# A change to a kernel

A Trainium2 kernel in raw Bass. Each change is traced through the code before it is run; then its result is given, and at the end why.

## The inputs

From the reference program:

~~~python
D_MODEL = 1024
BATCH = 1
SEQ = 512
DEPTH = 2
DEC_BATCH = 8
DEC_SEQ = 16
PAST_LEN = 128
CHUNK = 64
N_A = DEPTH // 2
N_B = DEPTH - N_A
GLA_HEADS = 4
GLA_DK = D_MODEL // 2 // GLA_HEADS
GLA_DV = D_MODEL // GLA_HEADS
GLA_RANK = 16
GLA_TAU = 16.0
GLA_BLOCK = 16
QK_W = GLA_HEADS * GLA_DK
V_W = GLA_HEADS * GLA_DV
GLA_IN = 2 * QK_W + 2 * V_W + GLA_RANK
ATT_HEADS = 16
ATT_KV_HEADS = 2
ATT_GROUP = ATT_HEADS // ATT_KV_HEADS
HEAD_DIM = D_MODEL // ATT_HEADS
KV_W = ATT_KV_HEADS * HEAD_DIM
WINDOW = 128
D_FF = 2816
CONV_W = 3
EPS = 1e-6
kernel_name = 'yoco_gla_swa_sink_convffn_stream_step'
_drawn_inputs = setup_inputs
def setup_inputs(seed: int = 0) -> dict:
    key = jax.random.key(seed)
    ks = jax.random.split(key, 32)
    f32 = jnp.float32
    def nrm(k, shape, scale=1.0):
        return jax.random.normal(k, shape, f32) * scale
    win_rows = min(WINDOW, PAST_LEN)
    return {
        'x_prompt': nrm(ks[0], (BATCH, SEQ, D_MODEL)),
        'x_sample': nrm(ks[1], (DEC_BATCH, DEC_SEQ, D_MODEL)),
        'state_gla': nrm(ks[2], (N_A, DEC_BATCH, GLA_HEADS, GLA_DK, GLA_DV)),
        'cache_k': nrm(ks[3], (DEC_BATCH, win_rows, ATT_KV_HEADS, HEAD_DIM)),
        'cache_v': nrm(ks[4], (DEC_BATCH, win_rows, ATT_KV_HEADS, HEAD_DIM)),
        'state_ffn_conv': nrm(ks[5], (DEPTH, DEC_BATCH, CONV_W - 1, 2 * D_FF)),
        'norm_mix': 1.0 + nrm(ks[6], (DEPTH, D_MODEL), 0.05),
        'norm_ffn': 1.0 + nrm(ks[7], (DEPTH, D_MODEL), 0.05),
        'norm_kv': 1.0 + nrm(ks[8], (D_MODEL,), 0.05),
        'norm_final': 1.0 + nrm(ks[9], (D_MODEL,), 0.05),
        'gla_w_in': nrm(ks[10], (N_A, D_MODEL, GLA_IN), D_MODEL ** -0.5),
        'gla_w_g2': nrm(ks[11], (N_A, GLA_RANK, QK_W), GLA_RANK ** -0.5),
        'gla_b_g2': nrm(ks[12], (N_A, QK_W), 0.1),
        'gla_g_onorm': 1.0 + nrm(ks[13], (N_A, GLA_DV), 0.05),
        'gla_w_out': nrm(ks[14], (N_A, V_W, D_MODEL), V_W ** -0.5),
        'w_kv': nrm(ks[15], (D_MODEL, 2 * KV_W), D_MODEL ** -0.5),
        'att_w_q': nrm(ks[16], (N_B, D_MODEL, ATT_HEADS * HEAD_DIM), D_MODEL ** -0.5),
        'att_sinks': nrm(ks[17], (N_B, ATT_HEADS), 1.0),
        'att_w_o': nrm(ks[18], (N_B, ATT_HEADS * HEAD_DIM, D_MODEL), (ATT_HEADS * HEAD_DIM) ** -0.5),
        'ffn_w_up': nrm(ks[19], (DEPTH, D_MODEL, 2 * D_FF), D_MODEL ** -0.5),
        'ffn_conv_w': nrm(ks[20], (DEPTH, CONV_W, 2 * D_FF), CONV_W ** -0.5),
        'ffn_conv_b': nrm(ks[21], (DEPTH, 2 * D_FF), 0.02),
        'ffn_w_down': nrm(ks[22], (DEPTH, D_FF, D_MODEL), D_FF ** -0.5),
    }
def setup_inputs(seed=0):
    import zlib
    import numpy as np
    out = dict(_drawn_inputs(seed))
    spreads = {}
    factors = {'att_sinks': 8.0, 'ffn_conv_b': 2.986}
    for name, (base, spread) in spreads.items():
        noise = np.random.default_rng([zlib.crc32(name.encode()), seed]).standard_normal(out[name].shape)
        drawn = base * np.exp(spread * noise) if base else spread * noise
        out[name] = __import__('jax').numpy.asarray(drawn.astype(out[name].dtype))
    for name, factor in factors.items():
        out[name] = (out[name] * factor).astype(out[name].dtype)
    return out
~~~

## The kernel

This version passes the check below. Parts that the changes do not touch are left out, as marked.

~~~python
from contextlib import ExitStack
import concourse.bass as bass
from concourse import mybir
ALU = mybir.AluOpType
ACT = mybir.ActivationFunctionType
AX = mybir.AxisListType
F32 = mybir.dt.float32
F32R = mybir.dt.float32r
BF16 = mybir.dt.bfloat16
D = 1024
SEQ = 512
NS, SL = 8, 16
T = SEQ + NS * SL
KT = D // 128
TT = T // 128
HALF = T // 2
# ... lines 17 to 21 left out
NIT = FT // 2
CW = SEQ + 2 + NS * (SL + 2)
CC = CW - 2
NH, HD, KVH, WIN, CH = 16, 64, 2, 128, 64
EPS = 1e-6
def build(nc, A, O):
    ctx = ExitStack()
    with ctx:
        top = [16512]
        def at(name, shape, dt, offset):
            return nc.alloc_sbuf_tensor_at(name, shape, dt, offset=offset)
# ... lines 33 to 43 left out
            top[0] += (n + 31) // 32 * 32
            return o
        def sem(name):
# ... lines 47 to 52 stand in the diff
        DRAW_AREA = top[0]
        DRAW = sb("d_raw", [128, 2, D])
        WH = sb("w_hi", [128, 4, KT, 128], F32R)
        WL = sb("w_lo", [128, 4, KT, 128], F32R)
        d_area = area(4 * 4 * D)
        DH = at("d_hi", [128, 2, D], F32R, d_area)
        DL = at("d_lo", [128, 2, D], F32R, d_area + 8 * D)
        e_area = area(12 * KT * T)
        ident = sb("ident", [128, 128])
        ones = sb("ones", [128, 128])
        RB = sb("rstd_cols", [128, T])
        RT = sb("rstd_rows", [128, TT])
# ... lines 65 to 77 left out
        SSH = sb("head_sq", [128, 20])
# ... lines 79 to 129 left out
        YHF = [at(f"gated_hi_last{j}", [128, T], F32R, fo[0] - size([128, 4, CC], F32) + 4 * CC * j) for j in range(2)]
        YLF = [at(f"gated_lo_last{j}", [128, T], F32R, fo[0] - size([128, 4, CC], F32) + 4 * CC * (2 + j)) for j in range(2)]
        Y = fb("gated", [128, 2, T])
        YH = fb("gated_hi", [128, 2, T], F32R)
        YL = fb("gated_lo", [128, 2, T], F32R)
        TLC = fb("tail_cols", [128, NIT, 4, 18])
# ... lines 136 to 153 left out
        NFB = at("norm_final_rows", [128, D], F32, xs_area + 4 * KT * T)
        FSQ = at("final_squares", [128, D], F32, e_area + 12 * KT * T - 8 * T)
        YO = at("y_rows", [128, TT, D], F32, xs_area)
        PS = ctx.enter_context(nc.psum_tensor("ps", [128, 8, 512], F32))
# ... lines 158 to 164 left out
        full = sem("full")
        free = sem("free")
# ... lines 167 to 170 left out
        dlo = sem("dlo")
# ... lines 172 to 175 left out
        rt_sq = sem("rt_sq")
        rstd = sem("rstd")
# ... lines 178 to 218 left out
        yl = sem("yl")
        st_c = sem("st_c")
        tl_g = sem("tl_g")
        s_str = sem("s_str")
        s_tout = sem("s_tout")
        ysq = sem("ysq")
# ... lines 225 to 232 left out
        s_cache = sem("s_cache")
        s_vs = sem("s_vs")
# ... lines 235 to 240 stand in the diff
        a_sc = sem("a_sc")
        a_chain = sem("a_chain")
# ... lines 243 to 252 left out
        T_GL, T_KQ, T_VR, T_WO = 0, 2, 10, 26
        T_F = [34, 96]
# ... lines 255 to 266 left out
        FFN_UNITS = 6 + 12 * (NIT - 1) + 2 + KT
        U_KV = U_WO + KT + FFN_UNITS
# ... lines 269 to 275 stand in the diff
        RC = [0, 2, 3, 5, 6]
        STATS_READ = [0, U_GL + 2, U_F[0] + 3, U_Q + 1]
        GO = [TT - 1] + list(range(TT - 1))
# ... lines 279 to 290 left out
        def unit(u, n=HALF):
# ... lines 292 to 296 left out
        def round_tile(act, n0, i=0, inc=1):
            p0 = n0 // 2
            act.wait_ge(s_raw[p0 % 2], 16 * (p0 // 2 + 1) + 16 * i)
            half = (n0 % 2) * 128
            act.activation(WH[:, n0 % 4, :, :], WRAW[:, p0 % 2, :, half:half + 128],
                           ACT.Copy).then_inc(hi_done, inc)
        def rest_tile(v, n0, i=0, inc=1):
            p0 = n0 // 2
            half = (n0 % 2) * 128
# ... lines 306 to 321 stand in the diff
                    mm.then_inc(x_free, 1)
            mm.then_inc(full, 1)
        def fm_half(pe, n0, u0, f):
            for k in range(KT):
                for a, (w, x) in enumerate(((WH, XH), (WH, XL), (WL, XH))):
                    mm = pe.matmul(PS[:, 2 * (u0 % 4) + f, 0:HALF], w[:, n0 % 4, k, :],
                                   x[:, k, f * HALF:(f + 1) * HALF],
                                   start=(k == 0 and a == 0), stop=(k == KT - 1 and a == 2))
            return mm
        def tm_unit(pe, n0, u0, groups, i=0, fresh=None, release=False):
            pe.wait_ge(lo_done, n0 + 2 + 4 * i)
            pe.wait_ge(free, u0 - 3 + 8 * i)
            for f, t in enumerate(groups):
                for k in range(KT):
                    if fresh is not None:
                        pe.wait_ge(xl_done, fresh + k + 1)
                    for a, (x, w) in enumerate(((XH, WH), (XH, WL), (XL, WH))):
                        mm = pe.matmul(PS[:, 2 * (u0 % 4) + f, 0:256], x[:, k, 128 * t:128 * t + 128],
                                       w[:, n0 % 4:n0 % 4 + 2, k, :],
                                       start=(k == 0 and a == 0), stop=(k == KT - 1 and a == 2))
                    if release and k < KT - 1:
                        mm.then_inc(x_free, 1)
            mm.then_inc(full, 2 if release else 1)
        def stat_cols(pe, u, norm):
            pe.wait_ge(ss_done, (KT + 1) * norm)
            pe.wait_ge(free, u - 3)
            for f in range(2):
                mm = pe.matmul(PS[:, 2 * (u % 4) + f, 0:HALF], ones[:, :], SS[:, f * HALF:(f + 1) * HALF],
# ... lines 350 to 357 left out
        def root_cols(act, u):
            act.wait_ge(full, u + 1)
            act.activation(halves(RB[:, :]), unit(u), ACT.Sqrt, bias=eps[:, 0:1], scale=1.0 / D).then_inc(rt_sq, 1)
# ... lines 361 to 363 left out
        SSF = sb("final_sums", [128, TT])
# ... lines 365 to 368 left out
        def invert(v, count):
            v.wait_ge(rt_sq, count + 1)
            v.reciprocal(RB[:, :], RB[:, :]).then_inc(rstd, 1)
        def round_x(act, k, vec):
            act.activation(XH[:, k, :], X[:, k, :], ACT.Copy, scale=NW[:, vec + k:vec + k + 1]).then_inc(xh_done, 1)
        def rest_x(v, k, vec, base):
            v.wait_ge(xh_done, base + k + 1)
            v.scalar_tensor_tensor(out=XL[:, k, :], in0=X[:, k, :], scalar=NW[:, vec + k:vec + k + 1],
                                   in1=f32(XH[:, k, :]), op0=ALU.mult, op1=ALU.subtract).then_inc(xl_done, 1)
        def square_x(act, k, norm, k2=None, i=0):
# ... lines 379 to 381 left out
            x = X[:, k, :] if k2 is None else X[:, bass.ds(k2, 1), :].rearrange("p a t -> p (a t)")
            act.activation(SQ[:, k % 2, :], x, ACT.Square).then_inc(sq_done, 1)
        def add_and_resplit(v, n0, u0, vec, base):
            for j in range(KT - 1):
                add_x(v, j, u0 + j)
                rest_tile(v, n0 + 4 + j)
            for k in range(KT - 1):
                rest_x(v, k, vec, base)
            add_x(v, KT - 1, u0 + KT - 1)
            rest_x(v, KT - 1, vec, base)
            rest_tile(v, n0 + 4 + KT - 1)
        def square_and_resplit(act, n0, u0, norm, vec):
            for j in range(KT - 1):
                act.wait_ge(full, u0 + j + 1)
                round_tile(act, n0 + 4 + j)
                act.wait_ge(free, u0 + j + 1)
                square_x(act, j, norm)
            for k in range(KT - 1):
                act.wait_ge(x_free, 2 * (KT - 1) * (n0 // T_AO) + k + 1)
# ... lines 401 to 404 left out
            round_tile(act, n0 + 4 + KT - 1)
# ... lines 406 to 408 left out
        def add_squares(pool, k, norm, i=0):
            n = (KT + 1) * (norm - 1) + k
            pool.wait_ge(sq_done, KT * (norm - 1) + k + 1 + 4 * i)
            pool.wait_ge(ss_done, n + 1 + 4 * i)
            pool.tensor_tensor(SS[:, :], SS[:, :], SQ[:, k % 2, :], ALU.add).then_inc(ss_done, 1)
# ... lines 414 to 431 stand in the diff
                for m, u in enumerate(us):
                    w = u0 + base + u
                    if m == 0:
                        pe.wait_ge(yl, 2 * (NIT * L + i0) + 2 + 2 * i)
                    pe.wait_ge(dlo, 4 * (NIT * L + i0) + m // 2 + 1 + 4 * i)
                    pe.wait_ge(free, w - 3 + 12 * i)
                    for k in range(2):
                        for a, (wt, y) in enumerate(((DH, YH), (DH, YL), (DL, YH))):
# ... lines 440 to 445 stand in the diff
                n = NIT * (L + 1)
                for ms, k in ((range(4), 0), (range(4), 1), (range(4, 8), None)):
                    for m in ms:
                        w = u0 + base + m
                        pe.wait_ge(yl, 2 * n - (1 if k == 0 else 0))
                        if k != 1:
                            pe.wait_ge(dlo, 4 * (n - 1) + m // 2 + 1)
                            pe.wait_ge(free, w - 3)
                        for kk in ([k] if k is not None else [0, 1]):
                            for a, (wt, y) in enumerate(((DH, YHF), (DH, YLF), (DL, YHF))):
                                for f in range(2):
                                    mm = pe.matmul(PS[:, 2 * (w % 4) + f, 0:HALF], wt[:, kk, 128 * m:128 * m + 128],
                                                   y[kk][:, f * HALF:(f + 1) * HALF],
# ... lines 459 to 473 stand in the diff
            pe.wait_ge(free, u0 - 3)
            for n in range(NIT):
                b = 2 * (u0 % 4) + n // 8
                pe.transpose(PS[:, b, 64 * (n % 8):64 * (n % 8) + 64], STR[:, n, :], ident[0:64, 0:64])
            for c in range(4):
                o = 64 * (NIT - 8) + 2 * FT * c
                mm = pe.transpose(PS[:, b, o:o + 2 * FT], CRAW[:, c, :], ident[0:2 * FT, 0:2 * FT])
            mm.then_inc(full, 1)
            step(0, 0, True)
# ... lines 483 to 497 stand in the diff
                w = u0 + u
                if first and j == 0:
                    invert(v, RC[NORM_F[L]])
                    v.wait_ge(rstd, RC[NORM_F[L]] + 1)
# ... lines 502 to 514 stand in the diff
                v.tensor_tensor(UB[:, j, SEQ + 2:CW].rearrange("p (s c) -> p s c", s=NS)[:, :, 2:2 + SL],
                                PS[:, b + 1, nb:HALF].rearrange("p (s c) -> p s c", s=NS),
                                RB[:, SEQ:T].rearrange("p (s c) -> p s c", s=NS), ALU.mult).then_inc(free, inc)
            def tile_col(j, i0, i):
                return (FT if j >= 2 else 0) + j % 2 + 2 * i0 + 2 * i
            def conv_taps(j, i0, i):
# ... lines 521 to 523 left out
                v.scalar_tensor_tensor(out=CB[:, j, :], in0=UB[:, j, 1:1 + CC], scalar=CWT[:, 1, bass.ds(c, 1)],
                                       in1=CB[:, j, :], op0=ALU.mult, op1=ALU.add).then_inc(conv, 1)
                v.wait_ge(conv, 2 * n + 1 + 8 * i)
                v.scalar_tensor_tensor(out=CB[:, j, :], in0=UB[:, j, 2:2 + CC], scalar=CWT[:, 2, bass.ds(c, 1)],
                                       in1=CB[:, j, :], op0=ALU.mult, op1=ALU.add).then_inc(conv, 1)
            def gate(j, i0, i):
# ... lines 530 to 532 left out
                v.tensor_tensor(Y[:, j, 0:SEQ], CB[:, j, 0:SEQ], CB[:, 2 + j, 0:SEQ], ALU.mult)
                a = CB[:, j, SEQ:CC].rearrange("p (s c) -> p s c", s=NS)[:, :, 2:2 + SL]
                b = CB[:, 2 + j, SEQ:CC].rearrange("p (s c) -> p s c", s=NS)[:, :, 2:2 + SL]
                v.tensor_tensor(Y[:, j, SEQ:T].rearrange("p (s c) -> p s c", s=NS), a, b, ALU.mult).then_inc(y_done, 1)
            def rest_y(j, i0, i):
                n = 2 * (NIT * L + i0) + j
                v.wait_ge(yh, n + 1 + 2 * i)
                hi, lo = (YHF[j], YLF[j]) if i0 == NIT - 1 else (YH[:, j, :], YL[:, j, :])
                v.tensor_tensor(lo[:, :] if i0 == NIT - 1 else lo, Y[:, j, :], f32(hi[:, :] if i0 == NIT - 1 else hi),
                                ALU.subtract).then_inc(yl, 1)
            def rest_down(c, i0, i):
                v.wait_ge(dhi, 4 * (NIT * L + i0) + c + 1 + 4 * i)
# ... lines 545 to 558 stand in the diff
                    evac(j, b + u, i, i0, False)
                    if ahead:
                        rest_tile(v, t0 + 4 * i0 + j + 4, i)
                    conv_taps(j, i0, i)
# ... lines 563 to 577 stand in the diff
            def first_step():
# ... lines 579 to 587 stand in the diff
            v.memset(UB[:, :, 0:2], 0.0)
            v.wait_ge(full, u0 + 1)
# ... lines 590 to 594 left out
            v.wait_ge(st_c, L + 1)
            first_step()
# ... lines 597 to 622 stand in the diff
                act.wait_ge(conv, 8 * (NIT * L + i0) + 2 * j + 2 + 8 * i)
                act.activation(CB[:, j, :], CB[:, j, :], ACT.Silu).then_inc(silu, 1)
            def round_y(j, i0, i):
                act.wait_ge(y_done, 2 * (NIT * L + i0) + j + 1 + 2 * i)
                hi = YHF[j][:, :] if i0 == NIT - 1 else YH[:, j, :]
                act.activation(hi, Y[:, j, :], ACT.Copy).then_inc(yh, 1)
            def round_down(c, i0, i):
                act.activation(DH[:, :, 256 * c:256 * c + 256], DRAW[:, :, 256 * c:256 * c + 256],
# ... lines 631 to 642 stand in the diff
                        if j == 3 and not final:
                            round_y(0, i0, i)
                        tile_ahead(j, u0 + b + u)
                        tap0(j, i0, i, u0 + b + u)
                for j, u in zip((0, 1), gu):
                    w = u0 + b + u
                    if first and j == 0:
                        roots(act, u0 + 2)
                    tile_ahead(j, w)
                    if j == 1:
# ... lines 653 to 658 stand in the diff
                    round_y(1, i0, i)
# ... lines 660 to 667 stand in the diff
                    round_y(1, i0, i)
            step(0, 0, True)
# ... lines 670 to 676 stand in the diff
            for m in range(8 if nextnorm is not None else 0):
                square_x(act, m, nextnorm)
# ... lines 679 to 685 stand in the diff
                                   ones[:, 0:4].rearrange("p (a r) -> p a r", a=2), ALU.mult)
                pool.tensor_tensor(to[:, :, 2:18].rearrange("p a (s r) -> p a s r", s=NS),
                                   UB[:, a, SEQ + 2:CW].rearrange("p a (s c) -> p a s c", s=NS)[:, :, :, SL:SL + 2],
# ... lines 689 to 696 stand in the diff
            with pool.Fori(0, NIT - 2) as i:
                step(1, i)
# ... lines 699 to 705 left out
        def tail_stores(sp, L):
            sp.wait_ge(free, U_F[L] + FFN_UNITS)
            for j in range(4):
                tail_store(sp, L, j)
        def tail_store(sp, L, j):
            for o, r in ((O["conv_p"][L, 0], slice(18 * j, 18 * j + 2)),
                         (O["conv_s"][L].rearrange("s r c -> (s r) c"), slice(18 * j + 2, 18 * j + 18))):
                sp.dma_start(o.rearrange("r (h n two c) -> r h n two c", h=2, two=2, c=128)[:, j // 2, :, j % 2, :],
                             TLR[r, :, :]).then_inc(s_tout, 16)
        def ffn_sp(sp, L):
            t0 = T_F[L]
            def step(i0, i):
                for q in range(2):
                    p0 = t0 // 2 + 2 * i0 + q
# ... lines 720 to 724 left out
                if n:
                    sp.wait_ge(dlo, 4 * n + 4 * i)
# ... lines 727 to 780 left out
        def att_pe(pe):
# ... lines 782 to 905 left out
            for n in range(1, NATT + 3):
                if n < NATT:
                    scores(n)
                if n == NATT + 1:
                    pe.wait_ge(lo_done, T_AO + 1)
                    pe.wait_ge(a_ex, NATT - 1)
                    pe.wait_ge(a_ol, 2 * HALF // CH)
# ... lines 913 to 959 left out
        def att_dve(v):
            v.wait_ge(rt_sq, RC[2] + 1)
            v.reciprocal(RT[:, :], RT[:, :]).then_inc(rstd, 1)
            v.wait_ge(rstd, RC[2] + 1)
            for j, groups in enumerate(TMU):
                u = U_KV + j
                v.wait_ge(full, u + 1)
                if j == 1:
                    v.wait_ge(rt_sq, RC[2] + 2)
# ... lines 969 to 987 left out
            v.tensor_tensor(SKT[:, :], SKB[:, :], HB[:, :], ALU.mult).then_inc(sink_v, 1)
# ... lines 989 to 991 left out
            def maxima(n):
# ... lines 993 to 1004 left out
                v.tensor_reduce(m, sc, AX.X, ALU.max, negate=True).then_inc(a_chain, 1)
# ... lines 1006 to 1009 left out
            def normalise(n):
                b = n % 2
                v.wait_ge(a_ex, n + 1)
                v.tensor_tensor(ES[:, b, :], ES[:, b, :], SE[:, b, :], ALU.add).then_inc(a_sum, 1)
                v.wait_ge(a_sum, 2 * n + 1)
                v.reciprocal(ES[:, b, :], ES[:, b, :]).then_inc(a_sum, 1)
# ... lines 1016 to 1018 left out
                v.tensor_tensor(p, p, ES[:, b, :].rearrange("p (j k) -> p j k", k=1).to_broadcast([128, 4, w]), ALU.mult)                    .then_inc(a_p, 1)
# ... lines 1020 to 1031 left out
            v.reciprocal(RB[:, :], RB[:, :]).then_inc(rstd, 1)
            v.wait_ge(rstd, RC[2] + 2)
            for j in range(KT):
# ... lines 1035 to 1050 left out
                v.scalar_tensor_tensor(out=QF[:, j // 2, :, j % 2, :].rearrange("p (a c) q -> p a c q", a=2),
                                       in0=unit(u_q(j)).rearrange("p a (c q) -> p a c q", q=CH),
                                       scalar=HD ** -0.5, in1=RB[:, :].rearrange("p (a c q) -> p a c q", a=2, q=CH),
                                       op0=ALU.mult, op1=ALU.mult).then_inc(free, 1)
# ... lines 1055 to 1069 left out
        def att_act(act):
            load_table(act, ACT.Sqrt)
            act.wait_ge(s_stat, 1)
            act.activation(RT[:, :], PS[:, STAT_ROWS, 0:TT], ACT.Sqrt, bias=eps[:, 0:1], scale=1.0 / D).then_inc(rt_sq, 1)
# ... lines 1074 to 1077 left out
            mm.then_inc(rt_sq, 1)
# ... lines 1079 to 1090 left out
            def exponentials(n):
# ... lines 1092 to 1096 left out
                for j in range(4):
                    c, y = (j % 2, j // 2) if n < NPR else (j // 2, j % 2)
                    act.activation(probs(n, w * j, w), PS[:, score_bank(n) + c, w * y:w * y + w], ACT.Exp,
                                   bias=NM[:, b, j:j + 1], accum_out=ES[:, b, j:j + 1])
                act.activation(SE[:, b, :], SE[:, b, :], ACT.Exp).then_inc(a_ex, 1)
            def to_sbuf(n):
# ... lines 1103 to 1106 left out
                if key_parts(n)[0]:
                    act.activation(PTA[:, b, :], PS[:, prob_bank(0), :], ACT.Copy).then_inc(a_pt, 1)
                else:
                    act.activation(PTB[:, b, 0:256], PS[:, prob_bank(1), 0:256], ACT.Copy).then_inc(a_pt, 1)
            def round_out(n):
                act.wait_ge(a_o, n + 1)
                i_, oh, _ = heads_out(n)
                act.activation(oh, i_, ACT.Copy).then_inc(a_oh, 1)
            act.wait_ge(full, U_KC + 2)
            for n in range(NATT + 4):
# ... lines 1117 to 1119 left out
                    to_sbuf(n - 2)
                if n < NATT:
                    exponentials(n)
# ... lines 1123 to 1169 stand in the diff
        def vector_loads(act):
            vecs = ((0, A["norm_mix"].rearrange("l (k p) -> (l k) p", p=128)),
                    (16, A["norm_ffn"].rearrange("l (k p) -> (l k) p", p=128)),
# ... lines 1173 to 1178 left out
        def front_sp(sp):
# ... lines 1180 to 1193 left out
            sp.dma_start(XSP, X[:, :, :]).then_inc(s_spill, 16)
# ... lines 1195 to 1230 left out
            sp.dma_start(X[:, :, :], XSP).then_inc(s_xback, 16)
# ... lines 1232 to 1236 left out
        def front_pool(pool):
            pool.memset(ident[:, :], 0.0).then_inc(s_setup, 1)
# ... lines 1239 to 1271 left out
            for l, (v, ns, w) in enumerate(views):
                sup = w if l == 0 else 2 * w
                pool.affine_select(out=v, in_=v, compare_op=ALU.is_ge, fill=0.0, base=0,
                                   pattern=[[-sup, ns], [0, w]], channel_multiplier=1).then_inc(s_mask, 1)
# ... lines 1276 to 1279 left out
            for l, (v, ns, w) in list(enumerate(views))[1:]:
                pool.affine_select(out=v, in_=v, compare_op=ALU.is_ge, fill=0.0, base=w - 1,
                                   pattern=[[2 * w, ns], [0, w]], channel_multiplier=-1).then_inc(s_mask, 1)
# ... lines 1283 to 1300 left out
        def front_pe(pe):
            pe.wait_ge(s_setup, 7)
            pe.wait_ge(s_const, 16 * 6)
            pe.transpose(PS[:, 0, 0:NVEC], NRAW[:, :], ident[0:NVEC, 0:NVEC]).then_inc(full, 1)
# ... lines 1305 to 1324 left out
            for k in range(KT):
                if k + 3 < KT:
                    to_columns(k + 3)
                if k == KT - 1:
                    pe.wait_ge(free, U_X + 7)
                    pe.wait_ge(rstd, 2)
# ... lines 1331 to 1376 left out
        def front_dve(v):
# ... lines 1378 to 1381 left out
            for k in range(KT):
                x = x_columns(k)
                v.wait_ge(xh_done, k + 1)
                v.scalar_tensor_tensor(out=XL[:, k, :], in0=x, scalar=NW[:, V_MIX + k:V_MIX + k + 1],
                                       in1=f32(XH[:, k, :]), op0=ALU.mult, op1=ALU.subtract).then_inc(xl_done, 1)
                v.tensor_copy(X[:, k, :], x).then_inc(free, 1)
# ... lines 1388 to 1391 left out
                if k == 3:
                    v.tensor_reduce(EO[:, 0:1], EV[:, :], AX.X, ALU.add).then_inc(dve, 1)
                    v.wait_ge(dve, 1)
                    v.tensor_scalar(EO[:, 1:2], EO[:, 0:1], -1.0, 1.0, ALU.mult, ALU.add).then_inc(dve, 1)
                if k == 4:
                    v.wait_ge(xsq_done, 2 * TT)
                    v.tensor_tensor(RT[:, :], SSH[:, 0:TT], SSH[:, TT:2 * TT], ALU.add).then_inc(xsq_done, 1)
                    rest_tile(v, 2)
                if k == 5:
                    v.wait_ge(rt_sq, 1)
                    v.reciprocal(RT[:, :], RT[:, :]).then_inc(rstd, 1)
                    v.wait_ge(rstd, 1)
                    for t in range(TT):
                        mm = v.tensor_scalar(SS[:, 128 * t:128 * t + 128], ident[:, :], RT[:, t:t + 1], None, ALU.mult)
                    mm.then_inc(rstd, 1)
            rest_tile(v, 3)
            v.wait_ge(full, U_GL + 2)
            v.wait_ge(rt_sq, 2)
            v.tensor_tensor(halves(GLS[0:RANK, :]), PS[0:RANK, 2 * GL_SLOT:2 * GL_SLOT + 2, 0:HALF],
                            halves(RB[0:RANK, :]), ALU.mult).then_inc(free, 3)
# ... lines 1412 to 1492 left out
        def front_act(act):
            def squares(n):
# ... lines 1495 to 1498 left out
                act.activation(SQ[:, n % 2, 0:D // 2], XIN[:, t, D // 2 * f:D // 2 * f + D // 2], ACT.Square,
                               accum_out=SSH[:, n:n + 1]).then_inc(xsq_done, 1)
# ... lines 1501 to 1547 left out
            for n, (g, p) in enumerate(OT_PARTS):
# ... lines 1549 to 1552 left out
                for e in range(2):
                    i_, oh, _ = ot_views(g, p, e)
# ... lines 1555 to 1566 left out
        def vr_group(pe, m):
            n0 = T_VR + 2 * (m // TT)
            t = GO[m % TT]
            pe.wait_ge(lo_done, n0 + 2)
            if m >= 2:
                h, is_v, _ = group(m - 2)
# ... lines 1573 to 1663 left out
        def gla_sums(v, h):
# ... lines 1665 to 1668 left out
            v.tensor_tensor_scan(B16[:, :], M16[:, :], LA[:, h, :], 0.0, ALU.mult, ALU.add).then_inc(cum, 1)
            v.tensor_tensor_scan(B128[:, :], M128[:, :], LA[:, h, :], 0.0, ALU.mult, ALU.add).then_inc(cum, 1)
# ... lines 1671 to 1681 left out
        def gla_operands(v, h):
# ... lines 1683 to 1685 left out
            v.tensor_tensor(qd(s), qd(s), QK[:, H + h, :], ALU.mult).then_inc(prep, 1)
# ... lines 1687 to 1712 left out
        def pool_operands(pool, h):
# ... lines 1714 to 1716 left out
            pool.tensor_tensor(QI[:, s, :], QI[:, s, :], QK[:, H + h, 0:SEQ], ALU.mult).then_inc(prepp, 1)
# ... lines 1718 to 1762 left out
        def gla_dve(v):
            def mask(n):
# ... lines 1765 to 1768 left out
                if g == TT - 1:
                    v.tensor_tensor(AT[:, n % 2, :], PS[:, SC_B, 0:128], MASK[:, 0, :], ALU.mult).then_inc(att, 1)
# ... lines 1771 to 1778 left out
            def after(n):
# ... lines 1780 to 1785 left out
                v.tensor_tensor(r, PS[:, O_B, 0:DV], r, ALU.mult).then_inc(og, 1)
                for x in range(4 if j == 0 else 1):
# ... lines 1788 to 1801 left out
                    else:
                        v.wait_ge(st_done, cnt)
                        v.scalar_tensor_tensor(out=ST[:, :], in0=ST[:, :], scalar=DEC[:, h % 2, j - 1:j],
                                               in1=PS[:, b, 0:DV], op0=ALU.mult, op1=ALU.add).then_inc(st_done, 1)
# ... lines 1806 to 1829 left out
        def gla_act(act):
            def keys(n):
# ... lines 1832 to 1838 left out
                else:
                    act.activation(KTK[:, 2 * (n % 2), :], PS[:, TR_B, 0:128], ACT.Copy).then_inc(kt_done, 1)
# ... lines 1841 to 1878 left out
        def _(sp):
# ... lines 1880 to 1885 left out
        def _(pool):
# ... lines 1887 to 1898 left out
        def _(act):
# ... lines 1900 to 1905 left out
        def _(v):
            front_dve(v)
# ... lines 1908 to 1921 stand in the diff
OUTPUTS = (("y_p", (1, SEQ, D)), ("y_s", (NS, SL, D)), ("gla_p", (1, 1, H, DK, DV)), ("k_p", (1, WIN, KVH, HD)),
           ("v_p", (1, WIN, KVH, HD)), ("conv_p", (2, 1, 2, 2 * DFF)), ("gla_s", (1, NS, H, DK, DV)),
           ("k_s", (NS, WIN, KVH, HD)), ("v_s", (NS, WIN, KVH, HD)), ("conv_s", (2, NS, 2, 2 * DFF)))
def kernel(**inputs):
# ... lines 1926 to 1934 left out
    for i, (name, shape) in enumerate(OUTPUTS):
# ... lines 1936 to 1939 left out
~~~

## The check

Each version is built for the chip and then run in the instruction-level simulator with its race detector on. The run must end, and the outputs must be finite and agree with the reference within bounds. A version can fail by a data race, a semaphore race, a deadlock, NaN or inf, wrong values, a read of memory that it has not written, or a refusal by the build. The simulator fills memory that was never written with NaN and refuses most reads of bytes that still belong to an earlier tile.

## Change 1, to the kernel above

~~~diff
--- before.py
+++ after.py
@@ -47,6 +47,7 @@
             return ctx.enter_context(nc.semaphore(name))
         x_area, xs_area = area(4 * KT * T), area(8 * KT * T)
         X = at("x_res", [128, KT, T], F32, x_area)
+        XR = at("x_rows", [128, KT, TT, 128], F32, x_area)
         XH = at("x_hi", [128, KT, T], F32R, xs_area)
         XL = at("x_lo", [128, KT, T], F32R, xs_area + 4 * KT * T)
         WRAW = sb("w_raw", [128, 2, KT, 256])
@@ -235,6 +236,9 @@
         s_vn = sem("s_vn")
         s_nfb = sem("s_nfb")
         s_y = sem("s_y")
+        y_out = sem("y_out")
+        xr_full = sem("xr_full")
+        xr_free = sem("xr_free")
         azero = sem("azero")
         sink_v = sem("sink_v")
         qz = sem("qz")
@@ -269,7 +273,8 @@
         U_Q, U_KT, U_KC = U_KV + 4, U_KV + 8, U_KV + 10
         U_AO = U_KC + 6
         U_F = [U_WO + KT, U_AO + KT]
-        U_Y = U_F[1] + FFN_UNITS
+        ROW_UNITS = 9
+        U_LAST = U_F[1] + 6 + ROW_UNITS * (NIT - 2)
         XF = [KT, 4 * KT]
         XLF = [KT, 4 * KT]
         NORM_F = [1, 3]
@@ -306,16 +311,17 @@
             v.wait_ge(hi_done, n0 + 1 + 4 * i)
             v.tensor_tensor(WL[:, n0 % 4, :, :], WRAW[:, p0 % 2, :, half:half + 128],
                             f32(WH[:, n0 % 4, :, :]), ALU.subtract).then_inc(lo_done, inc)
-        def fm_tile(pe, n0, u0, i=0, wstep=4, ustep=4, fresh=None, release=False):
+        def fm_tile(pe, n0, u0, i=0, wstep=4, ustep=4, fresh=None, release=False, at=None):
+            slot, need = at or (u0 % 4, u0 - 3)
             pe.wait_ge(lo_done, n0 + 1 + wstep * i)
-            if u0 >= 4:
-                pe.wait_ge(free, u0 - 3 + ustep * i)
+            if need > 0:
+                pe.wait_ge(free, need + ustep * i)
             for k in range(KT):
                 if fresh is not None:
                     pe.wait_ge(xl_done, fresh + k + 1)
                 for a, (w, x) in enumerate(((WH, XH), (WH, XL), (WL, XH))):
                     for f in range(2):
-                        mm = pe.matmul(PS[:, 2 * (u0 % 4) + f, 0:HALF], w[:, n0 % 4, k, :],
+                        mm = pe.matmul(PS[:, 2 * slot + f, 0:HALF], w[:, n0 % 4, k, :],
                                        x[:, k, f * HALF:(f + 1) * HALF],
                                        start=(k == 0 and a == 0), stop=(k == KT - 1 and a == 2))
                 if release and k < KT - 1:
@@ -414,18 +420,33 @@
         def add_x(v, m, u0, i=0, ustep=12, inc=1):
             v.wait_ge(full, u0 + 1 + ustep * i)
             v.tensor_tensor(halves(X[:, m, :]), halves(X[:, m, :]), unit(u0), ALU.add).then_inc(free, inc)
-        def fu(i0):
-            return 0 if i0 == 0 else 6 + 12 * (i0 - 1)
-        def fpos(first, last=False):
-            if last:
-                return [0, 1], list(range(4, 12)), [2, 3]
-            return ([1, 3], None, [4, 5]) if first else ([0, 1], list(range(2, 10)), [10, 11])
+        def ups(L):
+            return ROW_UNITS if L else 12
+        def fu(i0, L):
+            return 0 if i0 == 0 else 6 + ups(L) * (i0 - 1)
+        def fpos(L, first, last=False):
+            if first:
+                return [1, 3], None, [4, 5]
+            if L:
+                return ([0, 1], list(range(4, 9)), [2, 3]) if last else ([0, 1], list(range(2, 7)), [7, 8])
+            return ([0, 1], list(range(4, 12)), [2, 3]) if last else ([0, 1], list(range(2, 10)), [10, 11])
+        def place(L, i0, u):
+            b = U_F[L] + fu(i0, L)
+            if L == 0 or i0 == 0:
+                return (b + u) % 4, b + u - 3
+            if i0 < NIT - 1:
+                p, need = ((0, -2), (1, -2), (2, -1), (0, 1), (3, 0), (1, 2), (0, 4), (2, 3), (3, 5))[u]
+            else:
+                p, need = ((0, -2), (1, -2), (2, -1), (3, 0), (0, 1), (1, 2), (2, 3), (3, 4), (0, 5),
+                           (1, 6), (2, 7), (3, 8), (0, 9), (1, 10), (2, 11), (3, 12))[u]
+            return (U_F[1] + 2 + p) % 4, b + need
         TAILS = (range(6), range(6, NIT))
         def ffn_pe(pe, L):
             t0, u0 = T_F[L], U_F[L]
             def up(js, us, base, i0, i, first):
                 for j, u in zip(js, us):
-                    fm_tile(pe, t0 + 4 * i0 + j, u0 + base + u, i, 4, 12, fresh=XLF[L] if first and j == 0 else None)
+                    fm_tile(pe, t0 + 4 * i0 + j, u0 + base + u, i, 4, ups(L), fresh=XLF[L] if first and j == 0 else None,
+                            at=place(L, i0, u))
                     if first and j == 0:
                         stat_cols(pe, u0 + 2, NORM_F[L])
             def down(base, us, i0, i):
@@ -440,6 +461,20 @@
                             for f in range(2):
                                 mm = pe.matmul(PS[:, 2 * (w % 4) + f, 0:HALF], wt[:, k, 128 * m:128 * m + 128],
                                                y[:, k, f * HALF:(f + 1) * HALF],
+                                               start=(k == 0 and a == 0), stop=(k == 1 and a == 2))
+                    mm.then_inc(full, 1)
+            def rows_down(us, i0, i, at_i0, hi, lo):
+                for t, u in enumerate(us):
+                    slot, need = place(L, at_i0, u)
+                    if t == 0:
+                        pe.wait_ge(yl, 2 * (NIT * L + i0) + 2 + 2 * i)
+                        pe.wait_ge(dlo, 4 * (NIT * L + i0) + 4 + 4 * i)
+                    pe.wait_ge(free, need + ROW_UNITS * i)
+                    for k in range(2):
+                        for a, (y, wt) in enumerate(((hi, DH), (hi, DL), (lo, DH))):
+                            for f in range(2):
+                                mm = pe.matmul(PS[:, 2 * slot + f, :], y[k][:, 128 * t:128 * t + 128],
+                                               wt[:, k, 512 * f:512 * f + 512],
                                                start=(k == 0 and a == 0), stop=(k == 1 and a == 2))
                     mm.then_inc(full, 1)
             def last_down(base):
@@ -459,15 +494,32 @@
                                                    start=(kk == 0 and a == 0), stop=(kk == 1 and a == 2))
                         if k != 0:
                             mm.then_inc(full, 1)
+            def to_rows():
+                for k in range(KT):
+                    if k == 0:
+                        pe.wait_ge(free, u0 + 3)
+                    if k >= 2:
+                        pe.wait_ge(xr_free, k - 1)
+                    b = row_bank(k)
+                    for t in range(TT):
+                        mm = pe.transpose(PS[:, b + t // 4, 128 * (t % 4):128 * (t % 4) + 128],
+                                          X[:, k, 128 * t:128 * t + 128], ident[:, :])
+                    mm.then_inc(xr_full, 1)
+                pe.wait_ge(xr_free, KT)
             def step(i0, i, first=False):
                 final = i0 == NIT - 1
-                gu, du, vu = fpos(first, final)
-                b = fu(i0)
+                gu, du, vu = fpos(L, first, final)
+                b = fu(i0, L)
                 up([0, 1], gu, b, i0, i, first)
+                if L and first:
+                    to_rows()
                 if final:
                     up([2, 3], vu, b, i0, i, first)
                 if du:
-                    down(b, du, i0 - 1, i)
+                    if L:
+                        rows_down(du, i0 - 1, i, i0, [YH[:, k, :] for k in range(2)], [YL[:, k, :] for k in range(2)])
+                    else:
+                        down(b, du, i0 - 1, i)
                 if not final:
                     up([2, 3], vu, b, i0, i, first)
             pe.wait_ge(s_str, 96 * (L + 1))
@@ -483,15 +535,26 @@
             with pe.Fori(0, NIT - 2) as i:
                 step(1, i)
             step(NIT - 1, 0)
-            last_down(fu(NIT - 1) + 12)
-            pe.wait_ge(tl_g, 2 * NIT * (L + 1))
-            for q, ns in enumerate(TAILS):
-                u = u0 + FFN_UNITS - 2 + q
-                pe.wait_ge(free, u - 3)
-                for j, n in enumerate(ns):
-                    mm = pe.transpose(PS[0:72, 2 * (u % 4) + j // 4, 128 * (j % 4):128 * (j % 4) + 128],
-                                      TLC[:, n, :, :].rearrange("p a b -> p (a b)"), ident[:, :])
-                mm.then_inc(full, 1)
+            def tails():
+                pe.wait_ge(tl_g, 2 * NIT * (L + 1))
+                for q, ns in enumerate(TAILS):
+                    slot, need = tail_place(L, q)
+                    pe.wait_ge(free, need)
+                    for j, n in enumerate(ns):
+                        mm = pe.transpose(PS[0:72, 2 * slot + j // 4, 128 * (j % 4):128 * (j % 4) + 128],
+                                          TLC[:, n, :, :].rearrange("p a b -> p (a b)"), ident[:, :])
+                    mm.then_inc(full, 1)
+            if L:
+                tails()
+                rows_down(range(11, 16), NIT - 1, 0, NIT - 1, [x[:, :] for x in YHF], [x[:, :] for x in YLF])
+            else:
+                last_down(fu(NIT - 1, L) + 12)
+                tails()
+        def row_bank(k):
+            return 2 * ((U_F[1] + (0 if k % 2 else 2)) % 4)
+        def tail_place(L, q):
+            u = U_F[0] + FFN_UNITS - 2 + q
+            return place(1, NIT - 1, 9 + q) if L else (u % 4, u - 3)
         def ffn_dve(v, L, last, nextvec, nextx):
             t0, u0 = T_F[L], U_F[L]
             def evac(j, u, i, i0, first):
@@ -502,13 +565,13 @@
                     inc = 2
                 else:
                     inc = 1
-                v.wait_ge(full, w + 1 + 12 * i)
+                v.wait_ge(full, w + 1 + ups(L) * i)
                 if j == 0 and not first:
                     v.wait_ge(tl_g, 2 * (NIT * L + i0) + 2 * i)
                 if j == 0:
                     v.tensor_copy(UB[:, :, SEQ + 2:CW].rearrange("p a (s c) -> p a s c", s=NS)[:, :, :, 0:2],
                                   STC[:, bass.ds(i0 + i, 1), :].rearrange("p o (a s r) -> p (o a) s r", a=4, s=NS))
-                b = 2 * (w % 4)
+                b = 2 * place(L, i0, w - u0 - fu(i0, L))[0]
                 nb = SEQ - HALF
                 v.tensor_tensor(UB[:, j, 2:2 + HALF], PS[:, b, 0:HALF], RB[:, 0:HALF], ALU.mult)
                 v.tensor_tensor(UB[:, j, 2 + HALF:2 + SEQ], PS[:, b + 1, 0:nb], RB[:, HALF:SEQ], ALU.mult)
@@ -545,14 +608,14 @@
                 v.tensor_tensor(DL[:, :, 256 * c:256 * c + 256], DRAW[:, :, 256 * c:256 * c + 256],
                                 f32(DH[:, :, 256 * c:256 * c + 256]), ALU.subtract).then_inc(dlo, 1)
             def gate_tiles(i0, i, first, ahead):
-                b = fu(i0)
-                for j, u in zip((0, 1), fpos(first)[0]):
+                b = fu(i0, L)
+                for j, u in zip((0, 1), fpos(L, first)[0]):
                     evac(j, b + u, i, i0, first)
                     if ahead:
                         rest_tile(v, t0 + 4 * i0 + j + 4, i)
                     conv_taps(j, i0, i)
             def value_tiles(i0, i, vu, ahead, split):
-                b = fu(i0)
+                b = fu(i0, L)
                 for j, u in zip((2, 3), vu):
                     if j == 3 and split:
                         rest_y(0, i0, i)
@@ -563,15 +626,29 @@
                     gate(j - 2, i0, i)
                 if split:
                     rest_y(1, i0, i)
+            def add_rows(t, u, i0, i):
+                slot = place(L, i0, u)[0]
+                v.wait_ge(full, u0 + fu(i0, L) + u + 1 + ROW_UNITS * i)
+                v.tensor_tensor(XR[:, :, t, :], XR[:, :, t, :],
+                                PS[:, 2 * slot:2 * slot + 2, :].rearrange("p b (k c) -> p (b k) c", c=128), ALU.add)\
+                    .then_inc(free, 1)
             def add_down(i0, i, du):
+                if L:
+                    for t, u in enumerate(du):
+                        add_rows(t, u, i0, i)
+                        if t < 2 and i0 == NIT - 1:
+                            rest_y(t, i0, i)
+                    for c in range(4):
+                        rest_down(c, i0, i)
+                    return
                 for m, u in enumerate(du):
-                    add_x(v, m, u0 + fu(i0) + u, i)
+                    add_x(v, m, u0 + fu(i0, L) + u, i)
                     if m < 2 and i0 == NIT - 1:
                         rest_y(m, i0, i)
                     if m % 2:
                         rest_down(m // 2, i0, i)
             def step(i0, i):
-                _, du, vu = fpos(False)
+                _, du, vu = fpos(L, False)
                 gate_tiles(i0, i, False, True)
                 add_down(i0, i, du)
                 value_tiles(i0, i, vu, True, True)
@@ -579,9 +656,9 @@
                 gate_tiles(0, 0, True, True)
                 for c in range(4):
                     rest_down(c, 0, 0)
-                value_tiles(0, 0, fpos(True)[2], True, True)
+                value_tiles(0, 0, fpos(L, True)[2], True, True)
             def last_step():
-                _, du, vu = fpos(False, True)
+                _, du, vu = fpos(L, False, True)
                 gate_tiles(NIT - 1, 0, False, not last)
                 value_tiles(NIT - 1, 0, vu, not last, False)
                 add_down(NIT - 1, 0, du)
@@ -597,26 +674,43 @@
             with v.Fori(0, NIT - 2) as i:
                 step(1, i)
             last_step()
-            b = fu(NIT - 1) + 12
+            b = fu(NIT - 1, L) + 12
+            if L:
+                tail_rows(v, L)
+                v.wait_ge(s_nfb, 16)
+                for t in range(TT + 1):
+                    if t < TT:
+                        add_rows(t, 11 + t, NIT - 1, 0)
+                    if t:
+                        final_row(v, t - 1)
+                return
             for m in range(8):
-                if m == 7 and nextvec is not None:
+                if m == 7:
                     rest_x(v, 6, nextvec, nextx)
                 add_x(v, m, u0 + b + m)
-                if 0 < m < 7 and nextvec is not None:
+                if 0 < m < 7:
                     rest_x(v, m - 1, nextvec, nextx)
-            if nextvec is not None:
-                rest_x(v, 7, nextvec, nextx)
+            rest_x(v, 7, nextvec, nextx)
+            tail_rows(v, L)
+        def tail_rows(v, L):
             for q, ns in enumerate(TAILS):
-                u = u0 + FFN_UNITS - 2 + q
-                v.wait_ge(full, u + 1)
+                slot, need = tail_place(L, q)
+                v.wait_ge(full, U_LAST + 9 + q + 1 if L else U_F[0] + FFN_UNITS - 2 + q + 1)
                 o = TLR[:, ns[0]:ns[-1] + 1, :].rearrange("p n c -> p (n c)")
-                v.tensor_copy(o[:, 0:512], PS[0:72, 2 * (u % 4), :])
-                v.tensor_copy(o[:, 512:128 * len(ns)], PS[0:72, 2 * (u % 4) + 1, 0:128 * len(ns) - 512]).then_inc(free, 1)
+                v.tensor_copy(o[:, 0:512], PS[0:72, 2 * slot, :])
+                v.tensor_copy(o[:, 512:128 * len(ns)], PS[0:72, 2 * slot + 1, 0:128 * len(ns) - 512]).then_inc(free, 1)
+        def final_row(v, t):
+            v.wait_ge(rt_sq, RC[4] + t + 1)
+            v.reciprocal(RT[:, t:t + 1], RT[:, t:t + 1]).then_inc(rstd, 1)
+            v.wait_ge(rstd, RC[4] + t + 1)
+            v.scalar_tensor_tensor(out=YO[:, t, :].rearrange("p (k c) -> p k c", c=128), in0=XR[:, :, t, :],
+                                   scalar=RT[:, t:t + 1], in1=NFB[:, :].rearrange("p (k c) -> p k c", c=128),
+                                   op0=ALU.mult, op1=ALU.mult).then_inc(y_out, 1)
         def ffn_act(act, L, last, nextvec, nextnorm):
             t0, u0 = T_F[L], U_F[L]
             def tap0(j, i0, i, w):
                 c = (FT if j >= 2 else 0) + j % 2 + 2 * i0 + 2 * i
-                act.wait_ge(free, w + 1 + 12 * i)
+                act.wait_ge(free, w + 1 + ups(L) * i)
                 act.activation(CB[:, j, :], UB[:, j, 0:CC], ACT.Identity, scale=CWT[:, 0, bass.ds(c, 1)],
                                bias=CWT[:, 3, bass.ds(c, 1)]).then_inc(t0_done, 1)
             def do_silu(j, i0, i):
@@ -631,12 +725,12 @@
                                ACT.Copy).then_inc(dhi, 1)
             def step(i0, i, first=False, ahead=True):
                 final = i0 == NIT - 1
-                gu, du, vu = fpos(first, final)
-                b = fu(i0)
+                gu, du, vu = fpos(L, first, final)
+                b = fu(i0, L)
                 n = NIT * L + i0
                 def tile_ahead(j, w):
                     if ahead:
-                        act.wait_ge(full, w + 1 + 12 * i)
+                        act.wait_ge(full, w + 1 + ups(L) * i)
                         round_tile(act, t0 + 4 * i0 + j + 4, i)
                 def values():
                     for j, u in zip((2, 3), vu):
@@ -653,6 +747,12 @@
                         do_silu(0, i0, i)
                     tap0(j, i0, i, w)
                 do_silu(1, i0, i)
+                if L and first:
+                    for k in range(KT):
+                        act.wait_ge(xr_full, k + 1)
+                        b_ = row_bank(k)
+                        act.activation(X[:, k, :], PS[:, b_:b_ + 2, :].rearrange("p b c -> p (b c)")[:, 0:T], ACT.Copy)\
+                            .then_inc(xr_free, 1)
                 if final:
                     values()
                     round_y(0, i0, i)
@@ -660,8 +760,8 @@
                 for c in range(4):
                     if c == 0:
                         act.wait_ge(s_draw, 16 * (n + 1) + 16 * i)
-                    if du:
-                        act.wait_ge(full, u0 + b + du[2 * c + 1] + 1 + 12 * i)
+                    if du and (L == 0 or c == 0):
+                        act.wait_ge(full, u0 + b + du[4 if L else 2 * c + 1] + 1 + ups(L) * i)
                     round_down(c, i0, i)
                 if not final:
                     values()
@@ -670,7 +770,7 @@
             with act.Fori(0, NIT - 2) as i:
                 step(1, i)
             step(NIT - 1, 0, ahead=not last)
-            b = fu(NIT - 1) + 12
+            b = fu(NIT - 1, L) + 12
             for m in range(8 if nextnorm is not None else 0):
                 act.wait_ge(free, u0 + b + m + 1)
                 round_x(act, m, nextvec)
@@ -679,7 +779,7 @@
         def ffn_pool(pool, L):
             u0 = U_F[L]
             def gather(jj, w, i0, i):
-                pool.wait_ge(free, w + 1 + 12 * i)
+                pool.wait_ge(free, w + 1 + ups(L) * i)
                 a = slice(2 * jj, 2 * jj + 2)
                 to = TLC[:, bass.ds(i0 + i, 1), a, :].rearrange("p o a c -> p (o a) c")
                 pool.tensor_tensor(to[:, :, 0:2], UB[:, a, SEQ:SEQ + 2],
@@ -689,8 +789,8 @@
                                    ones[:, 0:4 * NS].rearrange("p (a s r) -> p a s r", a=2, s=NS), ALU.mult)\
                     .then_inc(tl_g, 1)
             def step(i0, i, first=False):
-                gu, du, vu = fpos(first)
-                b = fu(i0)
+                gu, du, vu = fpos(L, first, L == 1 and i0 == NIT - 1)
+                b = fu(i0, L)
                 gather(0, u0 + b + gu[1], i0, i)
                 gather(1, u0 + b + vu[1], i0, i)
             step(0, 0, True)
@@ -1123,47 +1223,27 @@
                 if n == 2:
                     round_tile(act, T_AQ + 4 + KT - 1)
             square_and_resplit(act, T_AO, U_AO, 3, V_FFN + KT)
-        def final_pe(pe):
-            for t in range(TT):
-                u = U_Y + t
-                pe.wait_ge(free, u - 3)
-                for k in range(KT):
-                    if t == 0:
-                        pe.wait_ge(free, U_Y - 2 - KT + k + 1)
-                    mm = pe.transpose(PS[:, 2 * (u % 4) + k // 4, 128 * (k % 4):128 * (k % 4) + 128],
-                                      X[:, k, 128 * t:128 * t + 128], ident[:, :])
-                mm.then_inc(full, 1)
         def final_act(act):
             load_table(act, ACT.Sqrt)
             for t in range(TT):
-                u = U_Y + t
-                act.wait_ge(full, u + 1)
+                act.wait_ge(free, U_LAST + 11 + t + 1)
                 if t:
                     act.wait_ge(ysq, t)
-                act.activation(FSQ[:, :], rows_unit(u), ACT.Square, accum_out=SSF[:, t:t + 1]).then_inc(ysq, 1)
+                act.activation(FSQ[:, :].rearrange("p (k c) -> p k c", c=128), XR[:, :, t, :], ACT.Square,
+                               accum_out=SSF[:, t:t + 1]).then_inc(ysq, 1)
                 act.wait_ge(ysq, t + 1)
                 act.activation(RT[:, t:t + 1], SSF[:, t:t + 1], ACT.Sqrt, bias=eps[:, 0:1], scale=1.0 / D).then_inc(rt_sq, 1)
-        def rows_unit(u):
-            return PS[:, 2 * (u % 4):2 * (u % 4) + 2, :].rearrange("p b c -> p (b c)")
-        def final_dve(v):
-            v.wait_ge(s_nfb, 16)
-            for t in range(TT):
-                u = U_Y + t
-                v.wait_ge(rt_sq, RC[4] + t + 1)
-                v.reciprocal(RT[:, t:t + 1], RT[:, t:t + 1]).then_inc(rstd, 1)
-                v.wait_ge(rstd, RC[4] + t + 1)
-                v.scalar_tensor_tensor(out=YO[:, t, :], in0=rows_unit(u), scalar=RT[:, t:t + 1], in1=NFB[:, :],
-                                       op0=ALU.mult, op1=ALU.mult).then_inc(free, 1)
         def final_sp(sp):
             yp = O["y_p"][0].rearrange("(t p) d -> p t d", p=128)
             ys = O["y_s"].rearrange("s l d -> (s l) d")
-            sp.wait_ge(full, U_F[1] + fu(NIT - 1) + 12)
+            sp.wait_ge(full, U_LAST + 4)
             sp.dma_start(NFB[:, :], A["norm_final"].rearrange("(o n) -> o n", o=1).to_broadcast([128, D])).then_inc(s_nfb, 16)
+            sp.wait_ge(free, U_LAST + 11)
+            for j in range(4):
+                tail_store(sp, 1, j)
             for t in range(TT):
-                sp.wait_ge(free, U_Y + t + 1)
+                sp.wait_ge(y_out, t + 1)
                 sp.dma_start(yp[:, t, :] if t < TT - 1 else ys, YO[:, t, :]).then_inc(s_y, 16)
-                if t < 4:
-                    tail_store(sp, 1, t)
             sp.wait_ge(s_y, 16 * TT)
             sp.wait_ge(s_tout, 2 * 128)
             sp.wait_ge(s_out, 16 * N_OUT)
@@ -1908,14 +1988,12 @@
             ffn_dve(v, 0, False, V_KV, XF[0] + KT)
             att_dve(v)
             ffn_dve(v, 1, True, None, 0)
-            final_dve(v)
         @block.tensor
         def _(pe):
             front_pe(pe)
             ffn_pe(pe, 0)
             att_pe(pe)
             ffn_pe(pe, 1)
-            final_pe(pe)
 INPUTS = ("x_prompt", "x_sample", "state_gla", "cache_k", "cache_v", "state_ffn_conv", "norm_mix", "norm_ffn",
           "norm_kv", "norm_final", "gla_w_in", "gla_w_g2", "gla_b_g2", "gla_g_onorm", "gla_w_out", "w_kv", "att_w_q",
           "att_sinks", "att_w_o", "ffn_w_up", "ffn_conv_w", "ffn_conv_b", "ffn_w_down")
~~~

### Trace

1. Hunks in order.
- `XR` aliases `x_area`; three new semaphores: `y_out`, `xr_full`, `xr_free`.
- `U_Y` goes. `ROW_UNITS = 9`, `U_LAST = U_F[1] + 6 + 9*(NIT-2)`.
- `fm_tile` takes `at=(slot, need)`.
- `ups`, `fu(i0, L)`, `fpos(L, ...)` and `place` set unit numbers, PSUM slots and `free` thresholds.
- PE gains `rows_down` and `to_rows`; tails get `tail_place` and run before the final row products in layer 1.
- DVE gains `add_rows`, `tail_rows`, `final_row`; ACT copies the transposes into `X`.
- Pool's `fpos` gets the last-step flag. `final_pe` and `final_dve` go; `final_act` and `final_sp` are retimed.

2. Unit counts. D_FF 2816 gives FT 22, NIT 11. Layer 0: 6 + 12*9 = 114 before the last step, +12, +8, +2 = 136 = `FFN_UNITS`, unchanged. Layer 1: 6 + 9*9 = 87 = `U_LAST - U_F[1]`. The last step has ups 0..3, rows 4..8, tails 9..10, rows 11..15. PE increments `full` in that order. DVE frees 0,1 (gate), 2,3 (value), 4..8, then 9,10, then 11..15, the same order. In a middle trip both sides go 0,1, then 2..6, then 7,8. `to_rows` touches neither counter, so they stay aligned.

3. Is any middle slot reused before release? With p as in `place`:
- u0 p0, previous holder old u6 = b-3; need b-2 covers it.
- u1 p1, old u5 = b-4; covered by b-2.
- u2 p2, old u7 = b-2; need b-1.
- u3 p0, holder u0; need b+1.
- u4 p3, old u8 = b-1; need b.
- u5 p1, u1; b+2. u6 p0, u3; b+4. u7 p2, u2; b+3. u8 p3, u4; b+5.

Every holder is freed exactly by its threshold or earlier. Slots do not depend on `i`, and thresholds add `ROW_UNITS * i`.

4. First middle trip, b = U_F+6. The first step used slots (U_F+u)%4. New u0 takes slot U_F+2 (stat unit 2), u1 takes U_F+3 (unit 3); both need U_F+4 frees. u2 takes slot U_F (unit 4), need U_F+5. u4 takes slot U_F+1 (unit 5), need U_F+6. All closed.

5. Last step: u3 p3 follows old u8 with need b; u4..u7 follow u0..u3 with needs 1..4; u8 follows u4 with 5; tails u9, u10 follow u5, u6 with 6, 7; rows u11..u15 follow u7..u11 with 8..12. Each equals holder index plus one. `evac`, `add_rows` and `tail_rows` take the slot from the same `place`, so reader and writer agree.

6. `to_rows`. Even k uses slot U_F+2, odd k slot U_F. The stat unit and unit 0 must be released: `pe.wait_ge(free, u0 + 3)`. The first gate `evac` ends with `inc = 2`, counting the stat unit, so units 0..2 are free. Unit 3 sits in slot U_F+3, elsewhere. k>=2 waits `xr_free` k-1, the copy of k-2, same slot. `pe.wait_ge(xr_free, KT)` precedes unit 4 in slot U_F. Can it deadlock? ACT gets to its copies after `do_silu(1)`, which needs DVE's gate convs and unit 3; PE issued unit 3 before `to_rows`. DVE then sits in `rest_down` until ACT's `round_down`, which follows the copies; nothing in `to_rows` awaits DVE beyond the first evac. No cycle.

7. Overwriting `X`. ACT writes `X[:, k, :]` after `xr_full` k+1, so PE has finished reading column tile k. DVE's `rest_x` reads of `X` precede `xl_done`, which the first up tile awaits. ACT's squares precede `sq_done`, pool's `ss_done`, and stat_cols. Later `add_rows` reads `XR` only after a `full` that PE issues behind the `xr_free` wait. 5 transposes of 128 give 640 values over two banks, and `[0:T]` lands as `XR[:, k, t, c]`. The element count KT*TT*128 = 5120 equals KT*T.

8. `rows_down` operands: stationary y[k] 128 tokens, moving `wt[:, k, 512f:...]`, out 512 fp32, one 2 KiB bank per matmul. `start` occurs once per bank. hi·DH + hi·DL + lo·DH is the same split product, transposed. `add_rows` views two adjacent banks as 8×128, matching `XR[:, :, t, :]`; one PSUM tensor input only, as the Trainium skill's PSUM page demands for VectorE.

9. Are DH, DL, YH or YL overwritten early? Each row unit reads the whole D width, so the old per-chunk release would not do. ACT's first `round_down` waits `du[4]`, the fifth row unit. DVE's `rest_down` follows all five `add_rows`. `round_y(0)` for the middle step comes in `values()` after that ACT wait, and `rest_y` after the adds. PE waits all of `dlo` (+4) and `yl` (+2). In the last step `YHF`/`YLF` are separate from YH/YL, and `rest_y` runs after adds t=0,1. u8 needs `free` b+5, supplied by add t=0 before the first `rest_y`, so no cycle with ACT, whose `round_y` calls precede its `full` wait.

10. Pool: the last gather waits `free` U_LAST+4 (vu=[2,3]), the evac of tile 3. Layer 0's last step keeps the later [10,11], only conservative. Tails wait `tl_g` 44 = 2*11*2, all gathers. DVE reaches `tail_rows` after the adds; PE issues tails before units 11..15, which match DVE's order.

11. Final phase. `final_act` waits `free` U_LAST+12+t, the release by `add_rows(t)`. `final_row(t-1)` follows `add_rows(t)`; its `rt_sq` wait needs only ACT on t-1, already released. RT is fenced by `rstd`, and NFB by `s_nfb`. NFB overlies XL: its load waits `full` U_LAST+4, after every up matmul. YO fills 5*1024*4 = 20480 bytes over XH, ending where NFB begins. Stores wait `y_out`.

12. FSQ now runs beside the last row matmuls reading DH, YHF. DH and DL precede `e_area`, YHF lies at CB's place before Y and TLC, while FSQ is in the area's last 5120 bytes. Exact offsets in between are left out. TLR was already being stored while FSQ was written before, so that pairing is not new. `tail_store` waits U_LAST+11, both TLR copies; 4*2*16 = 128 increments keep the `s_tout` total.

13. Repeated adds to `XR`: the next add for a t awaits a `full` whose PE threshold covers the previous add (u11 needs b+8, covering add t=0 at b+5). Ordered by semaphores, not just by queue.

14. `fm_tile` without `at` gives u0-3 > 0, the same as u0 >= 4. Nothing found fails. The riskiest new access is ACT's in-place overwrite of `X` under PE's transposes, closed by `act.wait_ge(xr_full, k + 1)`. Left-out lines (FSQ neighbours, semaphore total) leave a small doubt. The forecast is a pass.

Verdict before the run: it passes the check (chance of passing: 85 in 100).

### Result

The version read memory that it had not written, or went out of bounds.

~~~text
RuntimeError: Attempt to read data for sbuf tensor x_rows_50 (id: 7) accessed memory that's potentially conflicting with
  - x_res_49 (line 32, 
~~~

## Trying a fix

The simulator refused a read through `x_rows_50`, the tensor named `XR`, because its bytes potentially conflict with `x_res_49`, the tensor `X`; "line 32" stands beside `x_res_49`, and the message is cut after it. The change's line `XR = at("x_rows", [128, KT, TT, 128], F32, x_area)` places a second tensor on `x_area`. In layer 1 ACT's copies write `X[:, k, :]`. The first `add_rows` then reads `XR[:, :, t, :]`, which was never written under that name. Correct waits and equal addresses do not help, because the bytes belong to `X`. A repair has to use one tensor for writes and reads. Since T = TT*128, element (k, t, c) of `XR` is element (k, 128*t + c) of `X`, so a slice of `X` supplies it. `final_row` and `final_act` read `XR` too and need the same slice. Writing the transposes through `XR` would repair it as well, but would keep two owners of one area.

~~~diff
--- before.py
+++ after.py
@@ -48,5 +48,4 @@
         x_area, xs_area = area(4 * KT * T), area(8 * KT * T)
         X = at("x_res", [128, KT, T], F32, x_area)
-        XR = at("x_rows", [128, KT, TT, 128], F32, x_area)
         XH = at("x_hi", [128, KT, T], F32R, xs_area)
         XL = at("x_lo", [128, KT, T], F32R, xs_area + 4 * KT * T)
@@ -630,5 +629,5 @@
                 slot = place(L, i0, u)[0]
                 v.wait_ge(full, u0 + fu(i0, L) + u + 1 + ROW_UNITS * i)
-                v.tensor_tensor(XR[:, :, t, :], XR[:, :, t, :],
+                v.tensor_tensor(X[:, :, 128 * t:128 * t + 128], X[:, :, 128 * t:128 * t + 128],
                                 PS[:, 2 * slot:2 * slot + 2, :].rearrange("p b (k c) -> p (b k) c", c=128), ALU.add)\
                     .then_inc(free, 1)
@@ -704,5 +703,5 @@
             v.reciprocal(RT[:, t:t + 1], RT[:, t:t + 1]).then_inc(rstd, 1)
             v.wait_ge(rstd, RC[4] + t + 1)
-            v.scalar_tensor_tensor(out=YO[:, t, :].rearrange("p (k c) -> p k c", c=128), in0=XR[:, :, t, :],
+            v.scalar_tensor_tensor(out=YO[:, t, :].rearrange("p (k c) -> p k c", c=128), in0=X[:, :, 128 * t:128 * t + 128],
                                    scalar=RT[:, t:t + 1], in1=NFB[:, :].rearrange("p (k c) -> p k c", c=128),
                                    op0=ALU.mult, op1=ALU.mult).then_inc(y_out, 1)
@@ -1230,5 +1229,5 @@
                 if t:
                     act.wait_ge(ysq, t)
-                act.activation(FSQ[:, :].rearrange("p (k c) -> p k c", c=128), XR[:, :, t, :], ACT.Square,
+                act.activation(FSQ[:, :].rearrange("p (k c) -> p k c", c=128), X[:, :, 128 * t:128 * t + 128], ACT.Square,
                                accum_out=SSF[:, t:t + 1]).then_inc(ysq, 1)
                 act.wait_ge(ysq, t + 1)
~~~

All three users now reach the residual through `X`, the tensor that ACT's copies wrote, so no second owner remains. Each slice is [128, 8, 128] with the strides and addresses that `XR` had, so values, semaphore counts and the space total stay the same. The remaining risk is a later fault that the refusal hid, in the unit schedule or in what `FSQ` overlies. The printed waits close the schedule, so a pass is expected. Chance of passing: 86 in 100.

The patched version passed the check.

The run confirms that this refusal is gone and that none follows it; the patched version was not run on a chip. The patch quiets the check: addresses, values, waits and semaphore counts are what they were, with no added order. It gives up the name `XR` and no overlap. No run tested the edit of one reader without the others.

## Why change 1 failed

The rule comes from the check's text: the simulator refuses most reads of bytes that still belong to an earlier tile, and here ownership follows the tensor's name, not only its address. Before the change the residual in `x_area` had the one name `X` in the printed code, for its writers and for its readers, so the rule did not bite on it.

By the code's arithmetic this refusal describes no harm on a chip, where both names give the same addresses; that is not run.

The trace in hindsight. Step 7 went wrong. It showed that the layouts coincide and that `xr_free` orders the copies before `add_rows`, and took equal bytes plus order as sufficient. It never asked under which name the bytes were written before the first read through `XR`. Step 14 even chose this overwrite as the riskiest access, but closed it with `act.wait_ge(xr_full, k + 1)`, which settles order and not ownership.

The printed code shows the gap. `XR` is declared as a separate tensor, and its only use as an output is the in-place add in `add_rows`, which also takes it as an input.

On a recount, the slot thresholds of steps 3 to 5 and the orderings of steps 6, 9 and 13 hold. The patched version keeps them all and passes.

To carry over. When a change adds a second tensor over an area already in use, find for each read through either name the last write to its bytes. For this check, see that the write goes through that same name, even where addresses and semaphores agree.
